# A change to a kernel

A Trainium2 kernel in raw Bass. Each change is traced through the code before it is run; then its result is given, and at the end why.

## The inputs

From the reference program:

~~~python
D_MODEL = 1024
BATCH = 1
SEQ = 256
DEPTH = 2
LRU_WIDTH = 512
LRU_BLOCKS = 8
LRU_BLOCK = LRU_WIDTH // LRU_BLOCKS
LRU_C = 8.0
CONV_WIDTH = 4
RWKV_HEADS = 8
RWKV_HEAD = 64
RWKV_WIDTH = RWKV_HEADS * RWKV_HEAD
W_LORA = 64
A_LORA = 64
G_LORA = 128
LN_X_EPS = 1e-5 * RWKV_HEAD
MLSTM_HEADS = 8
MLSTM_HEAD = 128
MLSTM_WIDTH = MLSTM_HEADS * MLSTM_HEAD
MLSTM_CHUNK = 128
D_FF = 2816
N_EXPERTS = 8
TOP_K = 2
EXPERT_BLOCK = 256
RMS_EPS = 1e-6
EVEN_IN = 2 * LRU_WIDTH + 3 * RWKV_WIDTH + W_LORA + A_LORA + G_LORA
ODD_IN = 2 * MLSTM_WIDTH + 2 * MLSTM_HEADS
kernel_name = 'hybrid_rglru_rwkv7_mlstm_moe'
~~~

The reference program's inputs, by name, type and shape:

~~~text
x: float32 [1, 256, 1024]
l0_norm_mix: float32 [1024]
l0_w_in: float32 [1024, 2816]
l0_conv_w: float32 [4, 512]
l0_conv_b: float32 [512]
l0_gate_a_w: float32 [8, 64, 64]
l0_gate_a_b: float32 [512]
l0_gate_x_w: float32 [8, 64, 64]
l0_gate_x_b: float32 [512]
l0_lru_lambda: float32 [512]
l0_shift_mu: float32 [1792]
l0_w0: float32 [512]
l0_w_up: float32 [64, 512]
l0_a0: float32 [512]
l0_a_up: float32 [64, 512]
l0_g_up: float32 [128, 512]
l0_k_k: float32 [512]
l0_k_a: float32 [512]
l0_r_k: float32 [8, 64]
l0_ln_x_w: float32 [512]
l0_ln_x_b: float32 [512]
l0_w_out: float32 [1024, 1024]
l0_norm_ffn: float32 [1024]
l0_ffn_w1: float32 [1024, 2816]
l0_ffn_w3: float32 [1024, 2816]
l0_ffn_w2: float32 [2816, 1024]
l1_norm_mix: float32 [1024]
l1_w_in: float32 [1024, 2064]
l1_conv_w: float32 [4, 1024]
l1_conv_b: float32 [1024]
l1_wq: float32 [8, 128, 128]
l1_wk: float32 [8, 128, 128]
l1_wv: float32 [8, 128, 128]
l1_ig_b: float32 [8]
l1_fg_b: float32 [8]
l1_mh_norm_w: float32 [1024]
l1_w_out: float32 [1024, 1024]
l1_norm_ffn: float32 [1024]
l1_router: float32 [1024, 8]
l1_moe_w1: float32 [8, 1024, 2816]
l1_moe_w3: float32 [8, 1024, 2816]
l1_moe_w2: float32 [8, 2816, 1024]
final_norm: float32 [1024]
~~~

## The kernel

This version passes the check below. Parts that the changes do not touch are left out, as marked.

~~~python
from contextlib import ExitStack
import numpy as np
import concourse.bass as bass
from concourse import mybir
ALU = mybir.AluOpType
ACT = mybir.ActivationFunctionType
AX = mybir.AxisListType
F32 = mybir.dt.float32
I32 = mybir.dt.int32
U32 = mybir.dt.uint32
U8 = mybir.dt.uint8
P = 128
T = 256
D = 1024
KD = D // P
CH = T // P
F = 2816
NF = F // P
RS = NF // 2
GROUPS = [(0, 4), (4, 8), (8, 11)]
E = 8
HD = 64
L = 64
NC = T // L
LV = 6
DECAY = float(np.exp(-0.5))
SLOTS = 96
PASSES = -(-T // SLOTS)
HALF = F // 2
QN = HALF // 4
NB = QN // 32
STAGES = 2 * E
UNITS = STAGES * KD
TILES = STAGES * NB
USLOTS = 9
DSLOTS = 7
GATHERS = ((0, 2), (2, 5), (5, 8))
VECS = {}
NV = 0
# ... lines 40 to 46 left out
EPS, MEAN_D, ONES, BLK, IDENT, MEAN_H, BLKM, SU, IU, IOTA, ROWS = [2 * (i > 0) + P * (i - (i > 0)) for i in range(11)]
MASKS, LOW, EYE = ROWS + P, ROWS + 2 * P, ROWS + 2 * P + (LV - 1) * L
NCONST = EYE + L
# ... lines 50 to 77 left out
def hybrid_rglru_rwkv7_mlstm_moe(nc, A, out):
    ctx = ExitStack()
    with ctx:
        def sb(name, shape, dt=F32):
            return ctx.enter_context(nc.sbuf_tensor(name, shape, dt))
        def sem(name):
            return ctx.enter_context(nc.semaphore(name))
        REG = RS * D
        W = sb("W", [P, 3 * REG])
        RA, RB, RC = 0, REG, 2 * REG
        x = sb("x", [P, KD, T])
        xn = sb("xn", [P, KD, T])
        SN = 12900
        S = sb("S", [P, SN])
# ... lines 92 to 95 left out
        rs = sb("rs", [P, T])
        ps = ctx.enter_context(nc.psum_tensor("ps", [P, 8, 512], F32))
        def view(buf, start, pattern, /, **dims):
            n = 1
            for v in dims.values():
                n *= v
            return buf[:, start:start + n].rearrange(pattern, **dims)
        def col(name, j):
            return vec[:, VECS[name] + j:VECS[name] + j + 1]
        def con(at, rows=slice(0, P), n=P):
            return cf[rows, at:at + n]
        WIN_BLOCKS = [(20, 2), (12, 4), (8, 4), (0, 4), (16, 4), (4, 4)]
# ... lines 108 to 119 left out
        def take(n):
            nonlocal at
            at += n
            assert at <= SN
            return at - n
# ... lines 125 to 127 left out
        AR = view(S, take(2048), "p (j c a t) -> p j c a t", j=4, c=NC, a=2, t=L)
# ... lines 129 to 141 left out
        KB = RA + 2048
# ... lines 143 to 147 left out
        XX = view(W, RA, "p (q x j t) -> p q x j t", q=4, x=2, j=4, t=L)
        NR = view(W, KB, "p (q j a t) -> p q j a t", q=4, j=4, a=2, t=L)
        RBt = view(W, KB + 2048, "p (q j t) -> p q j t", q=4, j=4, t=L)
        M = view(W, KB + 3072, "p (q j t) -> p q j t", q=4, j=4, t=L)
        Z = view(W, KB + 4096, "p (q j t) -> p q j t", q=4, j=4, t=L)
        ML = view(W, KB + 5120, "p (l q j t) -> p l q j t", l=LV - 1, q=4, j=4, t=L)
        RHS = view(W, KB + 5120, "p (c u j v) -> p c u j v", c=CH, u=2, j=4, v=HD)
# ... lines 155 to 157 left out
        ST = view(W, KB + 11264, "p (c j v) -> p c j v", c=NC - 1, j=4, v=HD)
        XB = KB + 12288
# ... lines 160 to 162 left out
        U = view(W, XB + 6144, "p (c u j v) -> p c u j v", c=CH, u=2, j=4, v=HD)
# ... lines 164 to 166 left out
        OMM = misc[:, 48:62]
        OKA = misc[:, 62:66]
        DSC = misc[:, 66:82].rearrange("p (j c) -> p j c", j=4)
        w1r = view(W, RA, "p (k n) -> p k n", k=KD, n=RS * P)
        w3r = view(W, RB, "p (k n) -> p k n", k=KD, n=RS * P)
        w2r = view(W, RC, "p (s n) -> p s n", s=RS, n=D)
        sil0 = view(S, 0, "p (b t) -> p b t", b=4, t=T)
        hid0 = view(S, 1024, "p (b t) -> p b t", b=4, t=T)
        wxm = view(W, RA, "p (k n) -> p k n", k=KD, n=D)
        wgt = view(W, RA + KD * D, "p (k n) -> p k n", k=KD, n=16)
        sel = W[0:8, RA + KD * D + 128:RA + KD * D + 128 + 8 * P].rearrange("p (h n) -> p h n", h=8)
        wz = view(W, RB, "p (k n) -> p k n", k=KD, n=D)
        wo1 = view(W, RC, "p (k n) -> p k n", k=KD, n=D)
        wqkv = view(W, RC + KD * D, "p (a h n) -> p a h n", a=3, h=8, n=P)
        q1 = view(W, RA, "p (h t) -> p h t", h=8, t=T)
# ... lines 182 to 192 left out
        CN = view(S, take(512), "p (b t) -> p b t", b=2, t=T)
# ... lines 194 to 208 left out
        SG = view(S, take(E * T), "p (e t) -> p e t", e=E, t=T)
        OH = view(S, take(CH * E * SLOTS), "p (c e s) -> p c e s", c=CH, e=E, s=SLOTS)
        xtok = xn[:, :, :].rearrange("p (c k) t -> p c (k t)", c=CH)
        UN = 2 * 4 * QN
# ... lines 213 to 228 left out
        in_w1, in_w3, in_w2 = in_u[0:3], in_u[3:6], in_u[6:9]
        U_BASE, D_BASE = 2, 1
# ... lines 231 to 233 left out
        sq_done, mean_done, root_done, xn_done = sem("sq_done"), sem("mean_done"), sem("root_done"), sem("xn_done")
# ... lines 235 to 238 left out
        z_done, sg_done, am_done, a_done, g_done, g_out, cum_done, e_done = [sem(n) for n in
            ("z_done", "sg_done", "am_done", "a_done", "g_done", "g_out", "cum_done", "e_done")]
        lam_exp, sp4_done, lgelu = sem("lam_exp"), sem("sp4_done"), sem("lgelu")
        conv0, lgate, lgate_out, lth, lroot, y_lru = [sem(n) for n in
            ("conv0", "lgate", "lgate_out", "lth", "lroot", "y_lru")]
        ops_done, tr_done, tr_out, pair_done, pair_out, xt_init, m_raw, low_done, scaled = [sem(n) for n in
            ("ops_done", "tr_done", "tr_out", "pair_done", "pair_out", "xt_init", "m_raw", "low_done", "scaled")]
        zmm, zcp, xmm, xcp = sem("zmm"), sem("zcp"), sem("xmm"), sem("xcp")
        nv_done, nv_out, u_done, u_out, st_done, st_out, y_done, y_out = [sem(n) for n in
            ("nv_done", "nv_out", "u_done", "u_out", "st_done", "st_out", "y_done", "y_out")]
        ln_mm, ln_c, ln_sq, ln_root, bonus_mm, y_rw = [sem(n) for n in
            ("ln_mm", "ln_c", "ln_sq", "ln_root", "bonus_mm", "y_rw")]
        wo_done, res_done = sem("wo_done"), sem("res_done")
        up_done, silu_done, hid_done, down_done = [sem(n) for n in ("up_done", "silu_done", "hid_done", "down_done")]
        gt_done, p1, rows_in, row_g, row_m, rows_done, gtr_done, gtok_out = [sem(n) for n in
            ("gt_done", "p1", "rows_in", "row_g", "row_m", "rows_done", "gtr_done", "gtok_out")]
        xm_out, z_out, conv1, xc_done, qkv_done, qk_out, kv_out = [sem(n) for n in
            ("xm_out", "z_out", "conv1", "xc_done", "qkv_done", "qk_out", "kv_out")]
        bc_done, kq_done, dlog_done, exp_done, masked, wts_done, enm_out, qsc_done, kw_done = [sem(n) for n in
            ("bc_done", "kq_done", "dlog_done", "exp_done", "masked", "wts_done", "enm_out", "qsc_done", "kw_done")]
        cn_done, cn_out, sT_done, nd_done, h_done, hsq_done, hm_done, hroot_done, y1_done = [sem(n) for n in
            ("cn_done", "cn_out", "sT_done", "nd_done", "h_done", "hsq_done", "hm_done", "hroot_done", "y1_done")]
        lg_done, tk_done, tk_out, rt_exp_in, rt_exp, sel_done, pos_done, pos_out, slots_done, flag_done = [sem(n) for n in
            ("lg_done", "tk_done", "tk_out", "rt_exp_in", "rt_exp", "sel_done", "pos_done", "pos_out", "slots_done", "flag_done")]
        oh_done, ohg_done, sgt_done, sg_out = [sem(n) for n in ("oh_done", "ohg_done", "sgt_done", "sg_out")]
        m_u, m_silu, m_hid, m_ht, m_d, m_yout, m_sc, m_add, m_gather, m_xg = [sem(n) for n in
            ("m_u", "m_silu", "m_hid", "m_ht", "m_d", "m_yout", "m_sc", "m_add", "m_gather", "m_xg")]
        x_final, pos_shifted = sem("x_final"), sem("pos_shifted")
        SQ = {"mix0": 0, "ffn0": 1, "mix1": 2, "ffn1": 3, "final": 4}
        block = ctx.enter_context(nc.Block())
        TURNS = [("project", i) for i in range(10)] + [("gate", i) for i in range(4)] + [("project", 10)]
        PAIRS = []
# ... lines 271 to 273 left out
        SHIFTED = (0, 1, 2, 3, 4, 7, 8)
        MIXAT = {8 + i: i for i in range(4)} | {12 + i: 4 + i for i in range(4)} | {16 + i: 8 + i for i in range(4)} | {20: 12, 21: 13}
        def half(i):
            return slice(HD * i, HD * i + HD)
        @block.sync
        def _(sp):
# ... lines 280 to 287 left out
            def ring(w1, w3, w2, h, wait13, wait2):
                for g, (s0, s1) in enumerate(GROUPS):
                    c0, c1 = (RS * h + s0) * P, (RS * h + s1) * P
                    wait13(g)
                    sp.dma_start(w1r[:, :, s0 * P:s1 * P], w1[:, :, c0:c1]).then_inc(in_w1[g], 16)
                    sp.dma_start(w3r[:, :, s0 * P:s1 * P], w3[:, :, c0:c1]).then_inc(in_w3[g], 16)
                    wait2(g)
                    sp.dma_start(w2r[:, s0:s1, :], w2[:, RS * h + s0:RS * h + s1, :]).then_inc(in_w2[g], 16)
# ... lines 296 to 300 left out
            for g, (s0, s1) in enumerate(GROUPS):
                sp.dma_start(w1r[:, :, s0 * P:s1 * P], f1[:, :, s0 * P:s1 * P]).then_inc(in_w1[g], 16)
                sp.dma_start(w3r[:, :, s0 * P:s1 * P], f3[:, :, s0 * P:s1 * P]).then_inc(in_w3[g], 16)
            sp.wait_ge(wo_done, 4)
            for g, (s0, s1) in enumerate(GROUPS):
                sp.dma_start(w2r[:, s0:s1, :], f2[:, s0:s1, :]).then_inc(in_w2[g], 16)
            ring(f1, f3, f2, 1, lambda g: sp.wait_ge(up_done, GROUPS[g][1]),
                 lambda g: sp.wait_ge(down_done, GROUPS[g][1]))
            w = A["l1_w_in"].rearrange("(k p) n -> p k n", p=P)
            sp.wait_ge(up_done, NF)
            sp.dma_start(wgt, A["wgt"].rearrange("p (k n) -> p k n", k=KD)).then_inc(in_xm, 16)
            sp.dma_start(sel, A["sel"].rearrange("p (h n) -> p h n", h=8)).then_inc(in_xm, 16)
            sp.dma_start(wxm, w[:, :, 0:D]).then_inc(in_xm, 16)
            sp.dma_start(wz, w[:, :, D:2 * D]).then_inc(in_z, 16)
            sp.wait_ge(down_done, NF)
            sp.dma_start(wqkv, A["wqkv"].rearrange("p (a h n) -> p a h n", a=3, h=8)).then_inc(in_qkv, 16)
            sp.dma_start(wo1, A["l1_w_out"].rearrange("(k p) n -> p k n", p=P)).then_inc(in_wo1, 16)
            u13 = A["moe13"].rearrange("(u p) n -> u p n", p=P)
            u2 = A["moe2"].rearrange("(u p) n -> u p n", p=P)
            def load_u(n, u):
                sp.dma_start(w13[(UNITS * n + u) % USLOTS], u13[u].rearrange("p (w q n) -> p w q n", w=2, q=4)).then_inc(in_u[(UNITS * n + u) % USLOTS], 16)
            def load_d(n, v):
                sp.dma_start(w2t[(TILES * n + v) % DSLOTS], u2[v]).then_inc(in_d[(TILES * n + v) % DSLOTS], 16)
            def refill_up(n, g):
                for k in range(KD):
                    u = g * KD + k
                    if u + USLOTS < UNITS:
                        sp.wait_ge(m_u, UNITS * n + u + 1)
                        load_u(n, u + USLOTS)
            def refill_down(n, pair):
                for v in (2 * pair + DSLOTS, 2 * pair + 1 + DSLOTS):
                    if v < TILES:
                        sp.wait_ge(m_d, NB * E * n + pair + 1)
                        load_d(n, v)
            def refills(n):
                refill_up(n, 0)
                for e in range(E):
                    refill_up(n, 2 * e + 1)
                    for p in range(5):
                        refill_down(n, NB * e + p)
                    if e < E - 1:
                        refill_up(n, 2 * e + 2)
                    for p in range(5, NB):
                        refill_down(n, NB * e + p)
# ... lines 345 to 351 left out
            load_u(0, 0)
            sp.wait_ge(wo_done, 8)
            load_u(0, 8)
            sp.dma_start(wrt, A["wrt"].rearrange("p (k e) -> p k e", k=KD)).then_inc(in_rt, 16)
# ... lines 356 to 369 left out
            for k in range(KD):
                sp.wait_ge(xn_done, 4 * KD + k + 1)
                sp.dma_start(out[k * P:(k + 1) * P, :], xn[:, k, :]).then_inc(stored, 16)
            sp.wait_ge(stored, 16 * KD)
        @block.gpsimd
        def _(pool):
            n = [0]
            def step(ins):
                n[0] += 1
                ins.then_inc(pool_seq, 1)
                pool.wait_ge(pool_seq, n[0])
            nc.gpsimd.memset(lxp[:, :, 0:3], 0.0).then_inc(zeroed, 1)
            pool.wait_ge(in_con, 32)
            pool.wait_ge(proj, 1)
            nc.gpsimd.tensor_copy(XX[:, :, :, :, :].rearrange("p q x j t -> p (q x j) t"),
                                  con(EYE, n=L).unsqueeze(1).broadcast_to([P, 32, L])).then_inc(xt_init, 1)
            pool.wait_ge(e_done, 2)
            pool.wait_ge(ops_done, 1)
            for src, dst in ((Bm, Bs), (Kt, Ks)):
                nc.gpsimd.tensor_tensor(dst.rearrange("p j (c t) -> p (j c) t", c=NC), src[:, :, :].rearrange("p j (c t) -> p (j c) t", c=NC),
                                        DSC.rearrange("p j c -> p (j c)").unsqueeze(2).broadcast_to([P, 4 * NC, L]), ALU.mult).then_inc(scaled, 1)
            pool.wait_ge(m_raw, 2)
            for lv in range(2, LV):
                nc.gpsimd.tensor_tensor(ML[:, lv - 1].rearrange("p q j t -> p (q j) t"), M[:, :, :, :].rearrange("p q j t -> p (q j) t"),
                                        con(LOW + (lv - 1) * L, n=L).unsqueeze(1).broadcast_to([P, 16, L]), ALU.mult).then_inc(low_done, 1)
            pool.wait_ge(res_done, 16)
            nc.gpsimd.memset(xmp[:, :, 0:3], 0.0).then_inc(zeroed, 1)
            for h in range(8):
                pool.wait_ge(exp_done, h + 1)
                b = h % 2
                nc.gpsimd.tensor_tensor(dmat[:, b, :].rearrange("p (c t) -> p c t", c=CH), dmat[:, b, :].rearrange("p (c t) -> p c t", c=CH),
                                        con(IU).unsqueeze(1).broadcast_to([P, CH, P]), ALU.mult).then_inc(masked, 1)
        @block.tensor
        def _(pe):
            def mm(o, l, r, start, stop, **kw):
                return nc.tensor.matmul(o, l, r, start=start, stop=stop, **kw)
            def norm_mean(i, bank):
                for k in range(KD):
                    pe.wait_ge(sq_done, KD * i + k + 1)
                    ins = mm(ps[:, bank, 0:T], con(MEAN_D), xn[:, k, :], k == 0, k == KD - 1)
                ins.then_inc(mean_done, 1)
            pe.wait_ge(in_con, 32)
            norm_mean(0, 4)
            def drained(turn):
                kind, i = TURNS[turn]
                if kind == "gate":
                    pe.wait_ge(lgate_out, i + 1)
                elif i in SHIFTED:
                    pe.wait_ge(mixed, 2 * SHIFTED.index(i) + 2)
                else:
                    pe.wait_ge(lgact, 2 * (5, 6, 9, 10).index(i) + 2)
            def project(turn):
# ... lines 422 to 434 left out
            def lru_gate(turn):
                i = TURNS[turn][1]
                drained(turn - 4)
                for u in range(2):
                    j = 2 * (i % 2) + u
                    ins = mm(ps[:, turn % 4, u * T:(u + 1) * T], (gate_a, gate_x)[i // 2][:, j, :], xc0[:, j, :], True, True)
                ins.then_inc(lgate, 1)
# ... lines 442 to 459 left out
            def transposed(i, src):
                for c in range(CH):
                    for j in range(4):
                        ins = nc.tensor.transpose(ps[:, 4 + (2 * i + c) % 4, j * P:(j + 1) * P], src[:, j, c * P:(c + 1) * P], con(IDENT))
                    ins.then_inc(tr_done, 1)
# ... lines 465 to 473 left out
            pe.wait_ge(kk_sq, 1)
            pe.wait_ge(root_done, 1)
            for i in range(2):
                ins = mm(ps[:, 4 + i, :], con(BLK), tmp[:, 2 * i:2 * i + 2, :].rearrange("p j t -> p (j t)"), True, True)
# ... lines 478 to 539 left out
            def cols(c2, j):
                return slice(c2 * T + j * L, c2 * T + (j + 1) * L)
            def values_in(c2):
                for j in range(4):
                    for u in range(2):
                        for par in range(2):
                            ins = mm(ps[half(u), par, cols(c2, j)], NR[half(u), 2 * c2 + par, j, 0, :], Vt[half(u), c2, j, half(par)],
                                     c2 == 0 and j == 0, c2 == 0 and u == 0, skip_group_check=True)
                return ins
            def values_state(c):
                c2, u = divmod(c, 2)
                for j in range(4):
                    for par in range(2):
                        mm(ps[half(par), 4 + u, cols(c2, j)], Ktk[half(u), c2, j, half(par)], Vt[half(u), c2, j, half(par)],
                           c2 == 0 and j == 0, False, skip_group_check=True)
            def values_out(u):
                for c2 in range(CH):
                    for j in range(4):
                        for par in range(2):
                            mm(ps[half(par), 6 + u, cols(c2, j)], Vt[half(u), c2, j, half(par)], NR[half(u), 2 * c2 + par, j, 1, :],
                               c2 == 0 and j == 0, False, skip_group_check=True)
# ... lines 561 to 598 left out
            def project_out(w, ds, ks):
                for d in ds:
                    for k in ks:
                        ins = mm(ps[:, d // 2, (d % 2) * T:(d % 2 + 1) * T], w[:, k, d * P:(d + 1) * P],
                                 xn[:, k, :], k == 0 and d % 2 == 0, k == KD - 1, skip_group_check=True)
                    if d % 2 and ks[-1] == KD - 1:
                        ins.then_inc(wo_done, 1)
            pe.wait_ge(in_wo0, 16)
            pe.wait_ge(y_out, 2)
# ... lines 608 to 617 left out
                ins = mm(ps[:, 4 + i, :], con(BLKM), y0f[:, 2 * i:2 * i + 2, :].rearrange("p j t -> p (j t)"), True, True)
            ins.then_inc(ln_mm, 1)
            project_out(wo0, range(2, KD), range(4))
            for i in range(2):
                pe.wait_ge(y_rw, i + 1)
                project_out(wo0, range(KD), range(4 + 2 * i, 6 + 2 * i))
            norm_mean(1, 4)
            pe.wait_ge(root_done, 2)
            def up(f):
                h, s = divmod(f, RS)
                g = min(s // 4, 2)
                if s % 4 == 0:
                    pe.wait_ge(in_w1[g], 16 * (h + 1))
                    pe.wait_ge(in_w3[g], 16 * (h + 1))
                if f >= 4:
                    pe.wait_ge(hid_done, f - 3)
                for a, w in enumerate((w1r, w3r)):
                    for k in range(KD):
                        if f == 0 and a == 0:
                            pe.wait_ge(xn_done, KD + k + 1)
                        ins = mm(ps[:, 4 + f % 4, a * T:(a + 1) * T], w[:, k, s * P:(s + 1) * P], xn[:, k, :],
                                 k == 0, k == KD - 1)
                ins.then_inc(up_done, 1)
            def down(f):
                h, s = divmod(f, RS)
                if s % 4 == 0:
                    pe.wait_ge(in_w2[min(s // 4, 2)], 16 * (h + 1))
                pe.wait_ge(hid_done, f + 1)
                for d in range(KD):
                    ins = mm(ps[:, d // 2, (d % 2) * T:(d % 2 + 1) * T], w2r[:, s, d * P:(d + 1) * P], hid0[:, f % 4, :],
                             f == 0 and d % 2 == 0, f == NF - 1, skip_group_check=True)
                ins.then_inc(down_done, 1)
            up(0)
            up(1)
            pe.wait_ge(res_done, 8)
            for f in range(NF):
                if f + 2 < NF:
                    up(f + 2)
                down(f)
            norm_mean(2, 4)
            pe.wait_ge(in_xm, 48)
            for a in range(2):
                for k in range(KD):
                    if a == 0:
                        pe.wait_ge(xn_done, 2 * KD + k + 1)
                    ins = mm(ps[0:8, 5, a * T:(a + 1) * T], wgt[:, k, 8 * a:8 * a + 8], xn[:, k, :], k == 0, k == KD - 1)
            ins.then_inc(gt_done, 1)
            pe.wait_ge(res_done, 16)
            for i in range(8):
                w, c0 = (wxm, 2 * i * P) if i < 4 else (wz, (2 * i - 8) * P)
# ... lines 668 to 699 left out
            def spread(h):
                b0 = 4 * (h % 2)
                if h >= 2:
                    pe.wait_ge(enm_out, h - 1)
                    pe.wait_ge(qsc_done, h - 1)
                    pe.wait_ge(cn_out, h - 1)
                    pe.wait_ge(sT_done, h - 1)
                mm(ps[:, b0, :], sel[:, h, :], row[:, 2:4, :].rearrange("p n t -> p (n t)"), True, True)
                mm(ps[:, b0 + 1, 0:P], sel[:, h, :], row[:, 4, 0:P], True, True).then_inc(bc_done, 1)
                for c in range(CH):
                    ins = mm(ps[:, b0 + 2, c * P:(c + 1) * P], k1[:, h, c * P:(c + 1) * P], q1[:, h, c * P:(c + 1) * P], True, True)
                ins.then_inc(kq_done, 1)
# ... lines 712 to 761 left out
            def gather(n, i):
                e0, e1 = GATHERS[i]
                pe.wait_ge(oh_done, 2 * n + (1 if i == 0 else 2))
                o, w = (e1 - e0) * SLOTS, KD * n * len(GATHERS)
                for k in range(KD):
# ... lines 767 to 781 left out
            def scatter_matrices(n):
                pe.wait_ge(ohg_done, n + 1)
                for i in range(4):
                    if i >= 2:
                        pe.wait_ge(sg_out, 4 * n + i - 1)
                    for u in range(2):
                        for c in range(CH):
                            ins = nc.tensor.transpose(ps[:, 6 + i % 2, u * T + c * P:u * T + (c + 1) * P], OHg[:, 2 * i + u, c, :], con(IDENT))
                    ins.then_inc(sgt_done, 1)
            def scatter(n, e, r):
                if r == 0:
                    pe.wait_ge(m_yout, E * n + e + 1)
                if e == E - 1:
                    pe.wait_ge(m_add, 2 * (E * n + e))
                pe.wait_ge(m_hid, 3 * (STAGES * n + min(2 * e + 3, STAGES - 1)) + 1 + r)
                for d in range(4):
                    ins = mm(ps[:, 2 * r + d // 2, (d % 2) * T:(d % 2 + 1) * T], ye[:, (4 * r + d) * P:(4 * r + d + 1) * P],
                             SG[:, e, :], True, True)
                ins.then_inc(m_sc, 1)
            def up(n, g):
                e = g // 2
                if n or g:
                    pe.wait_ge(m_hid, 3 * (STAGES * n + g))
                if g >= 4 and g % 2 == 0:
                    pe.wait_ge(m_add, 2 * (E * n + e - 1))
                if g in (0, 4, 10):
                    pe.wait_ge(m_xg, 20 * n + {0: 4, 4: 12, 10: 20}[g])
                for k in range(KD):
                    u = UNITS * n + g * KD + k
                    pe.wait_ge(in_u[u % USLOTS], 16 * (U_BASE + u // USLOTS + 1))
                    for t in range(3):
                        for w in range(2):
                            for q in range(4):
                                ins = mm(ps[32 * q:32 * q + 32, 2 * t + w, 0:QN], xg[:, e, k, 32 * t:32 * t + 32],
                                         w13[u % USLOTS][:, w, q, :], k == 0, k == KD - 1)
                    ins.then_inc(m_u, 1)
# ... lines 818 to 836 left out
            def experts(n):
                gather(n, 0)
                up(n, 0)
                scatter_matrices(n)
                gather(n, 1)
                up(n, 1)
                gather(n, 2)
                pe.wait_ge(m_xg, 20 * n + 20)
                for p in range(5):
                    down(n, 0, p)
                for e in range(E):
                    if e < E - 1:
                        up(n, 2 * e + 2)
                    for p in range(5, NB):
                        down(n, e, p)
                    if e < E - 1:
                        up(n, 2 * e + 3)
                        for p in range(5):
                            down(n, e + 1, p)
                            if p in (1, 2):
                                scatter(n, e, p - 1)
                for r in range(2):
                    scatter(n, E - 1, r)
# ... lines 860 to 863 left out
            with pe.If(over != 0):
                for n in range(1, PASSES):
                    pe.wait_ge(m_add, 2 * E * n)
                    experts(n)
            norm_mean(4, 4)
        @block.scalar
        def _(act):
            n = [0]
            def step(ins):
                n[0] += 1
                ins.then_inc(act_seq, 1)
                act.wait_ge(act_seq, n[0])
            A_ = nc.scalar.activation
            act.dma_start(vec[:, :], A["vecs"]).then_inc(in_con, 16)
            act.dma_start(lm[:, :], A["lm"]).then_inc(in_late, 16)
            act.dma_start(gb[:, :], A["gb"]).then_inc(in_late, 16)
            def norm_squares(ready, each):
                for k in range(KD):
                    ready(k)
                    A_(xn[:, k, :], x[:, k, :], ACT.Square).then_inc(sq_done, 1)
            def norm_root(i, bank):
                A_(misc[:, 86:87], con(EPS, n=1), ACT.Sqrt)
                act.wait_ge(mean_done, i + 1)
                if i:
                    act.wait_ge(xn_done, KD * i)
                A_(rs[:, :], ps[:, bank, 0:T], ACT.Sqrt, bias=con(EPS, n=1)).then_inc(root_done, 1)
            act.wait_ge(in_x, 16)
            norm_squares(lambda k: None, None)
            act.wait_ge(in_con, 32)
            norm_root(0, 4)
            step(A_(SPM, vec[:, VECS["l0_lru_lambda"]:VECS["l0_lru_lambda"] + 4], ACT.Abs))
            A_(SPM, SPM, ACT.Exp, scale=-1.0).then_inc(lam_exp, 1)
            def shifted(i):
                act.wait_ge(proj, i + 1)
                act.wait_ge(omm_done, 1)
                for u in range(2):
                    m = MIXAT[PAIRS[i][2] + u]
                    A_(mix[:, m, :], ps[:, i % 4, u * T:(u + 1) * T], ACT.Copy, scale=OMM[:, m:m + 1]).then_inc(part, 1)
# ... lines 902 to 911 left out
            act.wait_ge(kk_ready, 1)
            A_(tmp[:, :, :], kk[:, :, :], ACT.Square).then_inc(kk_sq, 1)
            shifted(3)
            act.wait_ge(kk_sum, 1)
# ... lines 916 to 934 left out
            def m_copy(c2):
                act.wait_ge(pair_out, 3 * c2 + 3)
                for par in range(2):
                    ins = A_(M[:, 2 * c2 + par].rearrange("p j t -> p (j t)"), ps[:, 4 + 2 * c2 + par, 0:T], ACT.Copy)
                ins.then_inc(m_raw, 1)
# ... lines 940 to 977 left out
                A_(y0[:, :, :, u, :], ps[:, 6 + u, :].rearrange("p (c j t) -> p j c t", c=CH, j=4), ACT.Copy).then_inc(y_out, 1)
            act.wait_ge(ln_c, 1)
            A_(y0f[:, :, :], y1f[:, :, :], ACT.Square).then_inc(ln_sq, 1)
            act.wait_ge(ln_mm, 2)
            A_(y0f[:, :, :].rearrange("p j t -> p (j t)"), ps[:, 4:6, :].rearrange("p b n -> p (b n)"), ACT.Sqrt,
               bias=con(EPS + 1, n=1)).then_inc(ln_root, 1)
            act.wait_ge(wo_done, 4)
            norm_squares(lambda k: act.wait_ge(res_done, k + 1), None)
            norm_root(1, 4)
            for f in range(NF):
                act.wait_ge(up_done, f + 1)
                if f >= 4:
                    act.wait_ge(hid_done, f - 3)
                A_(sil0[:, f % 4, :], ps[:, 4 + f % 4, 0:T], ACT.Silu).then_inc(silu_done, 1)
            norm_squares(lambda k: act.wait_ge(res_done, 8 + k + 1), None)
            norm_root(2, 4)
            act.wait_ge(gt_done, 1)
            act.wait_ge(in_late, 32)
            A_(row[:, 0, :], ps[0:8, 5, 0:T], ACT.Identity, bias=gb[:, 0:1])
            A_(row[:, 1, :], ps[0:8, 5, T:2 * T], ACT.Identity, bias=gb[:, 1:2])
            step(A_(row[:, 2, :], ps[0:8, 5, T:2 * T], ACT.Abs, bias=gb[:, 1:2]))
# ... lines 999 to 1002 left out
            for j in range(8):
                act.wait_ge(conv1, j + 1)
                A_(xc1[:, j, :], xc1[:, j, :], ACT.Silu, bias=col("l1_conv_b", j)).then_inc(xc_done, 1)
            for i in range(4):
                act.wait_ge(p1, i + 5)
# ... lines 1008 to 1030 left out
            for i in range(4):
                act.wait_ge(h_done, 2 * i + 2)
                A_(xc1[:, 2 * i:2 * i + 2, :], h1[:, 2 * i:2 * i + 2, :], ACT.Square).then_inc(hsq_done, 1)
            A_(misc[:, 86:87], con(EPS, n=1), ACT.Sqrt)
            act.wait_ge(h_done, 8)
            for i in range(4):
                act.wait_ge(hm_done, i + 1)
                A_(q1[:, 2 * i:2 * i + 2, :], ps[:, i, :].rearrange("p (u t) -> p u t", u=2), ACT.Sqrt, bias=con(EPS, n=1)).then_inc(hroot_done, 1)
            act.wait_ge(wo_done, 8)
            norm_squares(lambda k: act.wait_ge(res_done, 16 + k + 1), None)
            norm_root(3, 4)
            act.wait_ge(tk_done, 4)
            for u in range(4):
                A_(xtok[:, u // 2, (u % 2) * 512:(u % 2 + 1) * 512], ps[:, u, :], ACT.Copy).then_inc(tk_out, 1)
            act.wait_ge(rt_exp_in, 1)
            A_(rt[:, 6, 0:2], rt[:, 6, 0:2], ACT.Exp).then_inc(rt_exp, 1)
            def gathered(n, i):
                e0, e1 = GATHERS[i]
                if i == 0:
                    for b in range(4):
                        act.wait_ge(m_gather, 20 * n + b + 1)
                        A_(xg[:, e0:e1, 2 * b:2 * b + 2, :].rearrange("p e k s -> p k e s"),
                           ps[:, b, 0:2 * (e1 - e0) * SLOTS].rearrange("p (k e s) -> p k e s", k=2, e=e1 - e0), ACT.Copy).then_inc(m_xg, 1)
                else:
                    for k in range(KD):
                        act.wait_ge(m_gather, 20 * n + 4 + 8 * (i - 1) + k + 1)
                        A_(xg[:, e0:e1, k, :], ps[:, 6 + k % 2, 0:(e1 - e0) * SLOTS].rearrange("p (e s) -> p e s", e=e1 - e0), ACT.Copy).then_inc(m_xg, 1)
            def scatter_matrices(n):
                for i in range(4):
                    act.wait_ge(sgt_done, 4 * n + i + 1)
                    A_(SG[:, 2 * i:2 * i + 2, :].rearrange("p e t -> p (e t)"), ps[:, 6 + i % 2, :], ACT.Copy).then_inc(sg_out, 1)
            def gate(n, g):
                act.wait_ge(m_u, KD * (STAGES * n + g + 1))
                for t in range(3):
                    i = 3 * (STAGES * n + g) + t
                    if i >= 2:
                        act.wait_ge(m_hid, i - 1)
                    A_(sil[:, i % 2, :], ps[:, 2 * t, 0:QN], ACT.Silu).then_inc(m_silu, 1)
            def expert_out(n, e):
                act.wait_ge(m_d, NB * (E * n + e + 1))
                if n or e:
                    act.wait_ge(m_sc, 2 * (E * n + e))
                for i in range(2):
                    for b2 in range(2):
                        ins = A_(ye[64 * b2:64 * b2 + 64, 512 * i:512 * (i + 1)], ps[64 * i:64 * i + 64, 6 + b2, :], ACT.Copy)
                ins.then_inc(m_yout, 1)
            def experts(n):
                gathered(n, 0)
                gate(n, 0)
                scatter_matrices(n)
                gathered(n, 1)
                gate(n, 1)
                gathered(n, 2)
                for e in range(E):
                    if e < E - 1:
                        gate(n, 2 * e + 2)
                    expert_out(n, e)
                    if e < E - 1:
                        gate(n, 2 * e + 3)
            experts(0)
            act.wait_ge(flag_done, 1)
            over = act.value_load(flag[0:1, 0:1], min_val=0, max_val=1)
            with act.If(over != 0):
                for turn in range(1, PASSES):
                    experts(turn)
            act.wait_ge(x_final, 1)
            norm_squares(lambda k: None, None)
            norm_root(4, 4)
        @block.vector
        def _(dve):
            V = nc.vector
            n = {}
            def step(ins, s=dve_seq):
                n[s.name] = n.get(s.name, 0) + 1
                ins.then_inc(s, 1)
                dve.wait_ge(s, n[s.name])
            def log1p_exp(y, s, s2, acc, top, out_scale, out):
                step(V.tensor_scalar(s, y, 2.0, None, ALU.add))
                step(V.reciprocal(s, s))
                step(V.tensor_tensor(s, y, s, ALU.mult))
                step(V.tensor_tensor(s2, s, s, ALU.mult))
                step(V.tensor_scalar(acc, s2, 1.0 / 17, None, ALU.mult))
                for d in (15, 13, 11, 9, 7, 5, 3):
                    step(V.scalar_tensor_tensor(acc, acc, 1.0 / d, s2, ALU.add, ALU.mult))
                step(V.scalar_tensor_tensor(acc, acc, 1.0, s, ALU.add, ALU.mult))
                step(V.scalar_tensor_tensor(acc, acc, 2.0, top, ALU.mult, ALU.add))
                step(V.tensor_scalar(out, acc, out_scale, None, ALU.mult))
            def normed(i, name, dst):
                dve.wait_ge(root_done, i + 1)
                step(V.reciprocal(rs[:, :], rs[:, :]))
                for k in range(KD):
                    V.scalar_tensor_tensor(dst[:, k, :], x[:, k, :], col(name, k), rs[:, :], ALU.mult, ALU.mult).then_inc(xn_done, 1)
            dve.wait_ge(in_con, 32)
            mu0 = VECS["l0_shift_mu"]
            V.tensor_scalar(OMM, vec[:, mu0:mu0 + 14], -1.0, 1.0, ALU.mult, ALU.add).then_inc(omm_done, 1)
            V.tensor_scalar(OKA, vec[:, VECS["l0_k_a"]:VECS["l0_k_a"] + 4], -1.0, 1.0, ALU.mult, ALU.add)
            dve.wait_ge(in_x, 16)
            normed(0, "l0_norm_mix", xn)
            lam = vec[:, VECS["l0_lru_lambda"]:VECS["l0_lru_lambda"] + 4]
            step(V.tensor_scalar(misc[:, 8:12], lam, -1.0, 0.0, ALU.mult, ALU.max))
            dve.wait_ge(lam_exp, 1)
            log1p_exp(SPM, misc[:, 12:16], misc[:, 16:20], misc[:, 20:24], misc[:, 8:12], 4.0, SP4)
            V.tensor_scalar(misc[:, 24:28], SP4, 1.0, None, ALU.mult).then_inc(sp4_done, 1)
            def shift(i):
                dve.wait_ge(part, 2 * SHIFTED.index(i) + 2)
                for u in range(2):
                    m = MIXAT[PAIRS[i][2] + u]
                    V.scalar_tensor_tensor(mix[:, m, 1:T], ps[:, i % 4, u * T:(u + 1) * T - 1],
                                           vec[:, mu0 + m:mu0 + m + 1], mix[:, m, 1:T], ALU.mult, ALU.add).then_inc(mixed, 1)
# ... lines 1140 to 1178 left out
            def conv(js):
                for j in js:
                    step(V.tensor_scalar(xc0[:, j, :], lxp[:, j, 3:259], col("l0_conv_w", 12 + j), col("l0_conv_b", j), ALU.mult, ALU.add))
                    for w in (2, 1, 0):
                        ins = V.scalar_tensor_tensor(xc0[:, j, :], lxp[:, j, w:w + T], col("l0_conv_w", 4 * w + j), xc0[:, j, :], ALU.mult, ALU.add)
                        step(ins, conv0 if (j, w) == (3, 0) else dve_seq)
# ... lines 1185 to 1216 left out
            for i, dst in enumerate((Vt, Vt, Bt, Bt)):
                dve.wait_ge(tr_done, i + 1)
                V.tensor_copy(dst[:, i % 2, :, :].rearrange("p j v -> p (j v)"), ps[:, 4 + i, :]).then_inc(tr_out, 1)
            dve.wait_ge(lgate_out, 4)
            step(V.tensor_tensor(li[:, :, :], li[:, :, :], xc0[:, :, :], ALU.mult))
# ... lines 1222 to 1224 left out
            def lru(part):
# ... lines 1226 to 1238 left out
                if part == 5:
                    dve.wait_ge(lgelu, 1)
                    V.tensor_tensor(xn[:, 0:4, :], xc0[:, :, :], gelu[:, :, :], ALU.mult).then_inc(y_lru, 1)
            for lv in range(1, LV):
                for q in range(4):
# ... lines 1244 to 1269 left out
            for i in range(2):
                j0 = slice(2 * i, 2 * i + 2)
                step(V.reciprocal(y0f[:, j0, :], y0f[:, j0, :]))
                step(V.tensor_tensor(y1f[:, j0, :], y1f[:, j0, :], y0f[:, j0, :], ALU.mult))
                for j in (2 * i, 2 * i + 1):
                    ins = V.tensor_scalar(y1f[:, j, :], y1f[:, j, :], col("l0_ln_x_w", j), col("l0_ln_x_b", j), ALU.mult, ALU.add)
                step(ins)
                step(V.tensor_tensor(y1f[:, j0, :], y1f[:, j0, :], v_[:, j0, :], ALU.add))
                V.tensor_tensor(xn[:, 4 + 2 * i:6 + 2 * i, :], y1f[:, j0, :], gate_rw[:, j0, :], ALU.mult).then_inc(y_rw, 1)
            def residual(k0, done, count):
                for d in range(4):
                    dve.wait_ge(done, count(d))
                    for u in range(2):
                        V.tensor_tensor(x[:, 2 * d + u, :], x[:, 2 * d + u, :], ps[:, d, u * T:(u + 1) * T], ALU.add).then_inc(res_done, 1)
            residual(0, wo_done, lambda d: d + 1)
            normed(1, "l0_norm_ffn", xn)
            for f in range(NF):
                dve.wait_ge(silu_done, f + 1)
                if f >= 4:
                    dve.wait_ge(down_done, f - 3)
                V.tensor_tensor(hid0[:, f % 4, :], sil0[:, f % 4, :], ps[:, 4 + f % 4, T:2 * T], ALU.mult).then_inc(hid_done, 1)
            residual(8, down_done, lambda d: NF)
            normed(2, "l1_norm_mix", xn)
            dve.wait_ge(rows_in, 1)
            step(V.tensor_scalar(row[:, 6, :], row[:, 1, :], -1.0, 0.0, ALU.mult, ALU.max))
# ... lines 1295 to 1316 left out
            def normalised(h):
                b0, s = 4 * (h % 2), h % 2
                dve.wait_ge(nd_done, h + 1)
                dve.wait_ge(enm_out, h + 1)
                step(V.tensor_tensor(den[:, s, :], enm[:, s, :], ps[:, b0 + 3, T:2 * T], ALU.max))
                step(V.scalar_tensor_tensor(den[:, s, :], ps[:, b0 + 3, T:2 * T], -1.0, den[:, s, :], ALU.mult, ALU.max))
                step(V.reciprocal(den[:, s, :], den[:, s, :]))
                V.tensor_tensor(h1[:, h, :], den[:, s, :], ps[:, b0 + 3, 0:T], ALU.mult).then_inc(h_done, 1)
            def exponent(h):
                b0, s = 4 * (h % 2), h % 2
                dve.wait_ge(bc_done, h + 1)
                if h >= 2:
                    dve.wait_ge(masked, h - 1)
                for c in range(CH):
                    ins = V.tensor_scalar(dlog[:, s, c * P:(c + 1) * P], ps[:, b0, c * P:(c + 1) * P], gtok[:, c, h:h + 1], 0.0, ALU.subtract, ALU.max)
                ins.then_inc(dlog_done, 1)
                V.tensor_tensor(qsc[:, s, :], q1[:, h, P:T], ps[:, b0 + 1, 0:P], ALU.mult).then_inc(qsc_done, 1)
# ... lines 1334 to 1336 left out
            for h in range(8):
                b0, s = 4 * (h % 2), h % 2
                dve.wait_ge(wts_done, h + 1)
                V.tensor_scalar(kw[:, s, :], kt1[:, h, 0, :], wts[:, h:h + 1], None, ALU.mult).then_inc(kw_done, 1)
                dve.wait_ge(masked, h + 1)
                dve.wait_ge(kq_done, h + 1)
# ... lines 1343 to 1383 left out
            def gather_matrices(n):
                for e in range(E):
                    for c in range(CH):
                        ins = V.tensor_scalar(OH[:, c, e, :], con(IOTA, n=SLOTS), rt[:, 14 + c, e:e + 1], None, ALU.is_equal)
                    if e in (1, E - 1):
                        ins.then_inc(oh_done, 1)
                for e in range(E):
                    for c in range(CH):
                        ins = V.tensor_scalar(OHg[:, e, c, :], con(ROWS), rt[:, 14 + c, e:e + 1], rt[:, 8 + c, e:e + 1], ALU.is_equal, ALU.mult)
                ins.then_inc(ohg_done, 1)
            def add(n, e, r):
                dve.wait_ge(m_sc, 2 * (E * n + e) + r + 1)
                V.tensor_tensor(x[:, 4 * r:4 * r + 4, :].rearrange("p d t -> p (d t)"), x[:, 4 * r:4 * r + 4, :].rearrange("p d t -> p (d t)"),
                                ps[:, 2 * r:2 * r + 2, :].rearrange("p b n -> p (b n)"), ALU.add).then_inc(m_add, 1)
            def hidden(n, g):
                e, h = divmod(g, 2)
                for t in range(3):
# ... lines 1401 to 1406 left out
                    if t == 0:
                        if g == 0:
                            dve.wait_ge(sgt_done, 4 * (n + 1))
                        if g >= 2:
                            dve.wait_ge(m_d, NB * (E * n + e - 1) + (NB if h else 6))
                    V.transpose(hidT[:, h, t, :], hid).then_inc(m_ht, 1)
            def experts(n):
                hidden(n, 0)
                hidden(n, 1)
                for e in range(E):
                    if e < E - 1:
                        hidden(n, 2 * e + 2)
                        hidden(n, 2 * e + 3)
                    for r in range(2):
                        add(n, e, r)
# ... lines 1422 to 1434 left out
    def a(name):
        return np.asarray(i[name])
# ... lines 1437 to 1464 left out
def kernel(**inputs):
    import concourse.bacc as bacc
    from concourse.bass_utils import run_bass_kernel_spmd
    nc = bacc.Bacc("TRN2", target_bir_lowering=False, num_devices=1)
    arrays = {f"in_{k}": v for k, v in inputs_of(inputs).items()}
    A = {k[3:]: nc.dram_tensor(k, v.shape, mybir.dt.from_np(v.dtype), kind="ExternalInput").ap() for k, v in arrays.items()}
    out = nc.dram_tensor("out_T", (D, T), F32, kind="ExternalOutput").ap()
    hybrid_rglru_rwkv7_mlstm_moe(nc, A, out)
    r = run_bass_kernel_spmd(nc, [arrays], core_ids=[0])
    return np.ascontiguousarray(r.results[0]["out_T"].T).reshape(1, T, D)
~~~

## The check

Each version is built for the chip and then run in the instruction-level simulator with its race detector on. The run must end, and the outputs must be finite and agree with the reference within bounds. A version can fail by a data race, a semaphore race, a deadlock, NaN or inf, wrong values, a read of memory that it has not written, or a refusal by the build. The simulator fills memory that was never written with NaN and refuses most reads of bytes that still belong to an earlier tile.

## Change 1, to the kernel above

~~~diff
--- before.py
+++ after.py
@@ -172,6 +172,8 @@
         w2r = view(W, RC, "p (s n) -> p s n", s=RS, n=D)
         sil0 = view(S, 0, "p (b t) -> p b t", b=4, t=T)
         hid0 = view(S, 1024, "p (b t) -> p b t", b=4, t=T)
+        xw0 = view(S, 2048, "p (k t) -> p k t", k=KD, t=T)
+        sq0 = view(S, 4096, "p (k t) -> p k t", k=KD, t=T)
         wxm = view(W, RA, "p (k n) -> p k n", k=KD, n=D)
         wgt = view(W, RA + KD * D, "p (k n) -> p k n", k=KD, n=16)
         sel = W[0:8, RA + KD * D + 128:RA + KD * D + 128 + 8 * P].rearrange("p (h n) -> p h n", h=8)
@@ -250,6 +252,7 @@
             ("ln_mm", "ln_c", "ln_sq", "ln_root", "bonus_mm", "y_rw")]
         wo_done, res_done = sem("wo_done"), sem("res_done")
         up_done, silu_done, hid_done, down_done = [sem(n) for n in ("up_done", "silu_done", "hid_done", "down_done")]
+        xw_done, raw_out = sem("xw_done"), sem("raw_out")
         gt_done, p1, rows_in, row_g, row_m, rows_done, gtr_done, gtok_out = [sem(n) for n in
             ("gt_done", "p1", "rows_in", "row_g", "row_m", "rows_done", "gtr_done", "gtok_out")]
         xm_out, z_out, conv1, xc_done, qkv_done, qk_out, kv_out = [sem(n) for n in
@@ -403,10 +406,10 @@
         def _(pe):
             def mm(o, l, r, start, stop, **kw):
                 return nc.tensor.matmul(o, l, r, start=start, stop=stop, **kw)
-            def norm_mean(i, bank):
+            def norm_mean(i, bank, squares=xn):
                 for k in range(KD):
                     pe.wait_ge(sq_done, KD * i + k + 1)
-                    ins = mm(ps[:, bank, 0:T], con(MEAN_D), xn[:, k, :], k == 0, k == KD - 1)
+                    ins = mm(ps[:, bank, 0:T], con(MEAN_D), squares[:, k, :], k == 0, k == KD - 1)
                 ins.then_inc(mean_done, 1)
             pe.wait_ge(in_con, 32)
             norm_mean(0, 4)
@@ -621,8 +624,15 @@
             for i in range(2):
                 pe.wait_ge(y_rw, i + 1)
                 project_out(wo0, range(KD), range(4 + 2 * i, 6 + 2 * i))
-            norm_mean(1, 4)
-            pe.wait_ge(root_done, 2)
+            def up_unscaled(f):
+                pe.wait_ge(in_w1[0], 16)
+                pe.wait_ge(in_w3[0], 16)
+                for k in range(KD):
+                    pe.wait_ge(xw_done, k + 1)
+                    for a, w in enumerate((w1r, w3r)):
+                        ins = mm(ps[:, 4 + f, a * T:(a + 1) * T], w[:, k, f * P:(f + 1) * P], xw0[:, k, :],
+                                 k == 0 and a == 0, k == KD - 1, skip_group_check=True)
+                ins.then_inc(up_done, 1)
             def up(f):
                 h, s = divmod(f, RS)
                 g = min(s // 4, 2)
@@ -633,7 +643,7 @@
                     pe.wait_ge(hid_done, f - 3)
                 for a, w in enumerate((w1r, w3r)):
                     for k in range(KD):
-                        if f == 0 and a == 0:
+                        if f == 2 and a == 0:
                             pe.wait_ge(xn_done, KD + k + 1)
                         ins = mm(ps[:, 4 + f % 4, a * T:(a + 1) * T], w[:, k, s * P:(s + 1) * P], xn[:, k, :],
                                  k == 0, k == KD - 1)
@@ -647,9 +657,11 @@
                     ins = mm(ps[:, d // 2, (d % 2) * T:(d % 2 + 1) * T], w2r[:, s, d * P:(d + 1) * P], hid0[:, f % 4, :],
                              f == 0 and d % 2 == 0, f == NF - 1, skip_group_check=True)
                 ins.then_inc(down_done, 1)
-            up(0)
-            up(1)
+            up_unscaled(0)
+            norm_mean(1, 7, sq0)
+            up_unscaled(1)
             pe.wait_ge(res_done, 8)
+            pe.wait_ge(root_done, 2)
             for f in range(NF):
                 if f + 2 < NF:
                     up(f + 2)
@@ -877,10 +889,10 @@
             act.dma_start(vec[:, :], A["vecs"]).then_inc(in_con, 16)
             act.dma_start(lm[:, :], A["lm"]).then_inc(in_late, 16)
             act.dma_start(gb[:, :], A["gb"]).then_inc(in_late, 16)
-            def norm_squares(ready, each):
+            def norm_squares(ready, squares=xn):
                 for k in range(KD):
                     ready(k)
-                    A_(xn[:, k, :], x[:, k, :], ACT.Square).then_inc(sq_done, 1)
+                    A_(squares[:, k, :], x[:, k, :], ACT.Square).then_inc(sq_done, 1)
             def norm_root(i, bank):
                 A_(misc[:, 86:87], con(EPS, n=1), ACT.Sqrt)
                 act.wait_ge(mean_done, i + 1)
@@ -888,7 +900,7 @@
                     act.wait_ge(xn_done, KD * i)
                 A_(rs[:, :], ps[:, bank, 0:T], ACT.Sqrt, bias=con(EPS, n=1)).then_inc(root_done, 1)
             act.wait_ge(in_x, 16)
-            norm_squares(lambda k: None, None)
+            norm_squares(lambda k: None)
             act.wait_ge(in_con, 32)
             norm_root(0, 4)
             step(A_(SPM, vec[:, VECS["l0_lru_lambda"]:VECS["l0_lru_lambda"] + 4], ACT.Abs))
@@ -981,15 +993,17 @@
             act.wait_ge(ln_mm, 2)
             A_(y0f[:, :, :].rearrange("p j t -> p (j t)"), ps[:, 4:6, :].rearrange("p b n -> p (b n)"), ACT.Sqrt,
                bias=con(EPS + 1, n=1)).then_inc(ln_root, 1)
-            act.wait_ge(wo_done, 4)
-            norm_squares(lambda k: act.wait_ge(res_done, k + 1), None)
-            norm_root(1, 4)
-            for f in range(NF):
+            norm_squares(lambda k: act.wait_ge(res_done, k + 1), sq0)
+            norm_root(1, 7)
+            for f in range(2):
+                act.wait_ge(raw_out, f + 1)
+                A_(sil0[:, f, :], sil0[:, f, :], ACT.Silu).then_inc(silu_done, 1)
+            for f in range(2, NF):
                 act.wait_ge(up_done, f + 1)
                 if f >= 4:
                     act.wait_ge(hid_done, f - 3)
                 A_(sil0[:, f % 4, :], ps[:, 4 + f % 4, 0:T], ACT.Silu).then_inc(silu_done, 1)
-            norm_squares(lambda k: act.wait_ge(res_done, 8 + k + 1), None)
+            norm_squares(lambda k: act.wait_ge(res_done, 8 + k + 1))
             norm_root(2, 4)
             act.wait_ge(gt_done, 1)
             act.wait_ge(in_late, 32)
@@ -1037,7 +1051,7 @@
                 act.wait_ge(hm_done, i + 1)
                 A_(q1[:, 2 * i:2 * i + 2, :], ps[:, i, :].rearrange("p (u t) -> p u t", u=2), ACT.Sqrt, bias=con(EPS, n=1)).then_inc(hroot_done, 1)
             act.wait_ge(wo_done, 8)
-            norm_squares(lambda k: act.wait_ge(res_done, 16 + k + 1), None)
+            norm_squares(lambda k: act.wait_ge(res_done, 16 + k + 1))
             norm_root(3, 4)
             act.wait_ge(tk_done, 4)
             for u in range(4):
@@ -1094,7 +1108,7 @@
                 for turn in range(1, PASSES):
                     experts(turn)
             act.wait_ge(x_final, 1)
-            norm_squares(lambda k: None, None)
+            norm_squares(lambda k: None)
             norm_root(4, 4)
         @block.vector
         def _(dve):
@@ -1115,9 +1129,12 @@
                 step(V.scalar_tensor_tensor(acc, acc, 1.0, s, ALU.add, ALU.mult))
                 step(V.scalar_tensor_tensor(acc, acc, 2.0, top, ALU.mult, ALU.add))
                 step(V.tensor_scalar(out, acc, out_scale, None, ALU.mult))
-            def normed(i, name, dst):
+            def inverse_root(i):
                 dve.wait_ge(root_done, i + 1)
                 step(V.reciprocal(rs[:, :], rs[:, :]))
+            def normed(i, name, dst):
+                if i != 1:
+                    inverse_root(i)
                 for k in range(KD):
                     V.scalar_tensor_tensor(dst[:, k, :], x[:, k, :], col(name, k), rs[:, :], ALU.mult, ALU.mult).then_inc(xn_done, 1)
             dve.wait_ge(in_con, 32)
@@ -1276,14 +1293,27 @@
                 step(ins)
                 step(V.tensor_tensor(y1f[:, j0, :], y1f[:, j0, :], v_[:, j0, :], ALU.add))
                 V.tensor_tensor(xn[:, 4 + 2 * i:6 + 2 * i, :], y1f[:, j0, :], gate_rw[:, j0, :], ALU.mult).then_inc(y_rw, 1)
-            def residual(k0, done, count):
+            def residual(k0, done, count, weight=None, dst=None):
                 for d in range(4):
                     dve.wait_ge(done, count(d))
                     for u in range(2):
                         V.tensor_tensor(x[:, 2 * d + u, :], x[:, 2 * d + u, :], ps[:, d, u * T:(u + 1) * T], ALU.add).then_inc(res_done, 1)
-            residual(0, wo_done, lambda d: d + 1)
-            normed(1, "l0_norm_ffn", xn)
-            for f in range(NF):
+                    for k in (2 * d, 2 * d + 1) if weight else ():
+                        dve.wait_ge(res_done, k0 + k + 1)
+                        V.tensor_scalar(dst[:, k, :], x[:, k, :], col(weight, k), None, ALU.mult).then_inc(xw_done, 1)
+            residual(0, wo_done, lambda d: d + 1, "l0_norm_ffn", xw0)
+            inverse_root(1)
+            for f in range(2):
+                dve.wait_ge(up_done, f + 1)
+                V.tensor_tensor(sil0[:, f, :], ps[:, 4 + f, 0:T], rs[:, :], ALU.mult).then_inc(raw_out, 1)
+                V.tensor_tensor(hid0[:, f, :], ps[:, 4 + f, T:2 * T], rs[:, :], ALU.mult)
+                if f == 0:
+                    normed(1, "l0_norm_ffn", xn)
+            for f in range(2):
+                dve.wait_ge(silu_done, f + 1)
+                dve.wait_ge(raw_out, f + 1)
+                step(V.tensor_tensor(hid0[:, f, :], hid0[:, f, :], sil0[:, f, :], ALU.mult), hid_done)
+            for f in range(2, NF):
                 dve.wait_ge(silu_done, f + 1)
                 if f >= 4:
                     dve.wait_ge(down_done, f - 3)
~~~

### Trace

1. Hunks in the diff's order.
   - Views `xw0` (S columns 2048–4095) and `sq0` (4096–6143) are added.
   - Semaphores `xw_done` and `raw_out` are added.
   - `norm_mean` takes a `squares` buffer.
   - Tensor: `norm_mean(1, 4)` and its root wait are replaced. `up_unscaled(f)` writes bank 4+f from `xw0`, the `xn_done` wait moves to f == 2, and the order becomes unscaled 0, `norm_mean(1, 7, sq0)`, unscaled 1, `res_done` 8, `root_done` 2.
   - Scalar: `norm_squares` takes a buffer. The `wo_done` 4 wait goes, `norm_root(1, 7)` reads bank 7, and two in-place Silus on `sil0` follow `raw_out`.
   - Vector: `inverse_root` is split from `normed`. `residual` may write `xw0`. A raw loop fills `sil0` and `hid0` for f = 0, 1, a second loop multiplies them, and the old loop starts at 2.

2. Space and prior owners. `sq0` ends at 6144, below SN = 12900. Can an old reader of these columns still be active? The first `xw0` write follows `wo_done` 1, which needs `project_out` with k up to 7, issued after `pe.wait_ge(y_rw, 2)`. That covers Vector's recurrent work and the Scalar work before `ln_root`. Later PE reads are `wo0` and `xn`. The placement of `wo0` is not printed; the load of `w2r` (in RC) waits on `wo_done` 4, which is consistent with RC rather than S. Nothing printed conflicts.

3. `residual` with weight, d = 0. Adds to x[0] and x[1] give `res_done` 1 and 2. Then `dve.wait_ge(res_done, k0 + k + 1)` waits for 1, then 2, before each read of x[k], giving `xw_done` 1 and 2. At d = 3 the waits are 7 and 8. Same-engine read after write is closed explicitly. The operand `col(weight, k)` is a [P,1] pointer scalar in SBUF, as in the `kw` line, and is legal.

4. `up_unscaled(0)`, bank 4. The matmul at k = 0, a = 0 has start and clears the bank's bits; a = 1, k = 0 has no start, finds clear bits in columns 256–511 and overwrites. From k = 1 both add. The Trainium skill's PSUM page states this idiom for groups on disjoint columns of one bank. Bank 4's earlier reader is the `ln_root` Sqrt. Lines 1244–1269 hold the Vector wait on it and are not printed, while `reciprocal(y0f)` precedes `y_rw`. Group 0 holds tiles 0–3, so `in_w1[0]` and `in_w3[0]` at 16 cover f = 0, 1 and also up(2) and up(3).

5. The mean in bank 7. The earlier Scalar read of banks 6 and 7 ends at `y_out`, and PE waits `y_out` 2. `sq_done` waits run 9..16, with Scalar writing `sq0[k]` after `res_done` k+1. `norm_root(1, 7)` needs `mean_done` 2 and `xn_done` 8. PE's next write to bank 7 is up(3), after `root_done` 2, so the read has ended.

6. Does the removed `wo_done` 4 wait matter? Formerly the squares overwrote `xn`, which PE was reading. Now they go to `sq0`. `xn` is rewritten by `normed(1)` after `root_done` 2, hence after `mean_done` 2, issued behind every `project_out` matmul; matmuls complete in program order. The wait went with the access it guarded.

7. Deadlock run. PE unscaled 0 needs `xw_done` 8. Vector reaches that using `wo_done` 1..4 only. Scalar squares, PE mean, Scalar root, Vector `inverse_root(1)`, then `up_done` 1 is already met. Vector f = 0 gives `raw_out` 1 and eight `xn_done` (9..16). PE unscaled 1 gives `up_done` 2, then up(2) gets `xn_done`. Scalar Silu 0 and 1 follow `raw_out` 1 and 2. `hid_done` 1 and 2 release down(0) and up(4). The chain ends.

8. Later reuse. up(4) writes bank 4 after `hid_done` 1; that multiply is behind both bank 4 reads on Vector. Bank 5 is likewise covered by `hid_done` 2. `rs` is rewritten only at norm 2, after `mean_done` 3, far behind the f = 1 read. `row`, `xmp` and other layer 1 buffers follow PE's last use of `xw0`. The arithmetic agrees: `rs` varies by token t and factors out of the contraction over k.

9. The in-place product on Vector. First loop, f = 0:
   `V.tensor_tensor(sil0[:, f, :], ps[:, 4 + f, 0:T], rs[:, :], ALU.mult).then_inc(raw_out, 1)`
   `V.tensor_tensor(hid0[:, f, :], ps[:, 4 + f, T:2 * T], rs[:, :], ALU.mult)`
   The second has no increment, and `raw_out` 1 fires at the instruction before it. Second loop, f = 0: `silu_done` >= 1, `raw_out` >= 1, then `hid0[0]` is read and overwritten. Which wait implies that the `hid0[0]` write has finished?

10. Each candidate:
    - `raw_out` >= 1 is met by the earlier `sil0` instruction and says nothing of `hid0[0]`.
    - `silu_done` >= 1 comes from a Scalar Silu that waited only for `raw_out` 1.
    - `up_done` >= 2, passed in the f = 1 trip, comes from PE matmuls gated by `xw_done` and weights.
    - `xn_done` 9..16 and `raw_out` 2 come from instructions behind the write, but Vector waits for neither before the f = 0 product. Vector's `raw_out` >= 2 wait stands in trip f = 1, after it.
    No wait covers it. Eight `normed` instructions and two multiplies lie between.

11. Is queue position enough? The Trainium skill's VectorE page says that the DRAIN does not make a same-engine read after write safe, and that a semaphore is treated as needed; it also reports that one intervening Vector instruction removed the stale read in its measurements. So stale values are unlikely, but a detector that orders accesses by semaphores has no edge here. The printed code steps its dependent Vector chains throughout, and step 3's `res_done` wait is kept even with an instruction between.

12. For f = 1 the same gap is closed: `step(..., hid_done)` in trip 0 waits for `hid_done` 1, whose instruction sits behind the `hid0[1]` write. Only `hid0[0]` stays open. `sil0[0]` closes through `raw_out`, Silu, `silu_done`.

13. Weighing. Banks, counts, legality and values all close. One access pair is left: the unsignalled write of `hid0[:, 0, :]` against its read and rewrite in the second loop, with no wait between them that covers it. The forecast is a data race report on `hid0` in SBUF; the doubt is whether the detector accepts program order on one engine with instructions between.

Verdict before the run: it fails with a data race (chance of passing: 34 in 100).

### Result

The version failed with a data race.

~~~text
RaceCondition: Single-core race (core 0)
READ(S) without proper synchronization with prior op WRITE(S) which is DVE instruction #203, but this READ is only synchronized with DVE instructions through #202.
Prior Instruction I-19759 : DVE TensorTensor out=[dt.float32@S_set+1024:[[12900, 128], [1, 256]]] in=[dt.float32@ps_set+2304:[[4096, 128], [1, 256]], dt.float32@rs_set:[[256, 128], [1, 256]]] op=AluOpType.mult 
Current Instruction I-19773 : DVE TensorTensor wait:S[raw_out]>=1 out=[dt.float32@S_set+1024:[[12900, 128], [1, 256]]] in=[dt.float32@S_set+1024:[[12900, 128], [1, 256]], dt.float32@S_set:[[12900, 128], [1, 256]]] op=AluOpType.mult  update:S[hid_done]++1
~~~

## Trying a fix

Steps 9 to 13 found this fault. DVE #203 is the unsignalled `hid0[:, 0, :]` write (S+1024, ps+2304), and the product's `raw_out` >= 1 reaches only #202, the `sil0` write. The product needs a wait on an increment behind that write; `raw_out` 2 is one and leaves Silu 0's start unchanged.

~~~diff
--- before.py
+++ after.py
@@ -1312,5 +1312,5 @@
             for f in range(2):
                 dve.wait_ge(silu_done, f + 1)
-                dve.wait_ge(raw_out, f + 1)
+                dve.wait_ge(raw_out, 2)
                 step(V.tensor_tensor(hid0[:, f, :], hid0[:, f, :], sil0[:, f, :], ALU.mult), hid_done)
             for f in range(2, NF):
~~~

`raw_out` 2 is raised by a Vector instruction after the `hid0[:, 0, :]` write, so waiting for it covers that write. The `hid0[:, 1, :]` write follows that increment but is covered by the step on `hid_done` 1 in the first product trip. Both increments are issued before the second loop, so no deadlock is added and no count changes. The remaining risk is a later fault the first report hid, likely in reuse of S or the banks through left-out lines. Chance of passing: 88 in 100.

The patched version passed the check.

The run confirms that waiting for `raw_out` 2 orders the `hid0[:, 0, :]` write before its reread; it was not run on a chip. The patch cures the fault and keeps the whole change. Product 0 also waits for the `sil0[:, 1, :]` multiply, already ahead of it in Vector's queue. The `hid0[:, 1, :]` write still has no increment and relies on the step on `hid_done` 1.

## Why change 1 failed

The rule, from the message, is that a same-engine read on Vector must be covered by a wait or an explicit drain that reaches the writer; the Trainium skill's VectorE page also says that the DRAIN after every DVE op does not make this safe. The kernel before change 1 formed `hid0` in one multiply and never reread it on Vector.

On a chip harm is unlikely: ten Vector instructions lie between, and the VectorE page measured one intervening instruction removing the stale read, though for other operations. Not run.

The trace in hindsight. Steps 9 and 10 decided it and hold: they named the unsignalled `hid0[0]` write and showed that no wait before the product reaches it. The count in step 10 holds too: eight `normed` instructions and two multiplies make ten.

The doubt left open in step 13 is settled for this Vector pair: the detector does not accept queue order with instructions between. Step 12 holds as well, since the patched version leaves the f = 1 pair to `hid_done` 1 and passes. Step 2 rested on left-out lines for the other owners of `S` and for `wo0`, and step 4 on lines 1244–1269 for the Vector wait. Step 5 did not say that the bank of the `bonus_mm` matmuls is left out too. The patched version, which keeps those views and banks, shows no report there.

To carry over. When a Vector instruction reads what an earlier Vector instruction wrote, check that an explicit drain stands between them or that the read is ordered, by its own wait or through a chain of waits on other engines, after an increment raised by the writing instruction itself or by a compute instruction behind it on that engine. The increment of the instruction before the write does not cover it.
